# A change to a kernel

A Trainium2 kernel in Tile. Each change is traced through the code before it is run; then its result is given, and at the end why.

## The inputs

From the reference program:

~~~python
D_MODEL = 1024
BATCH = 1
SEQ = 256
DEPTH = 1
HEAD_DIM = 64
ROT_DIM = HEAD_DIM // 4
ROPE_THETA = 500000.0
NORM_EPS = 1e-6
NEG_INF = -1e30
BIG = 1e30
A_HEADS = 8
A_BLOCK = 256
A_TOPK = 3
A_QBLOCK = 64
B_HEADS = 8
B_KV_HEADS = 2
B_GROUP = B_HEADS // B_KV_HEADS
CMP_LEN = 32
CMP_STRIDE = 16
CMP_HIDDEN = 256
SLC_BLOCK = 64
SLC_TOPN = 16
WINDOW = 512
B_QBLOCK = 64
PEER_HEADS = 8
PEER_NKEYS = 128
PEER_N = PEER_NKEYS * PEER_NKEYS
PEER_QDIM = 256
PEER_HALF = PEER_QDIM // 2
PEER_TOPK = 16
PEER_CHUNK = 128
A_WIDTH = A_HEADS * HEAD_DIM
B_WIDTH = B_HEADS * HEAD_DIM
B_KV_WIDTH = B_KV_HEADS * HEAD_DIM
N_BRANCH = 2
IN_COLS = 3 * A_WIDTH + B_WIDTH + 6 * B_KV_WIDTH + 3 * B_HEADS + N_BRANCH * D_MODEL
DEPTH_2 = 2
CHUNK = 64
MEM_LEN = 256
SGU_BLOCK = 128
A_GROUPS = 4
A_WIDTH_2 = D_MODEL // 2
A_GROUP_DIM = A_WIDTH_2 // A_GROUPS
POOL_WINDOWS = (2, 4, 8, 16)
B_WIDTH_2 = D_MODEL // 2
B_GROUP_DIM = B_WIDTH_2 // len(POOL_WINDOWS)
C_WIDTH = D_MODEL
CONV_K = 3
def setup_inputs(seed=0):
    out = dict(first_inputs(seed))
    for name, value in second_inputs(seed + 1).items():
        if name != "x":
            out[name + "_2"] = value
    return out
def setup_inputs(seed=0):
    import zlib
    import numpy as np
    out = dict(_drawn_inputs(seed))
    spreads = {}
    factors = {'b_merge': 3.157,
     'a_q_g': 4.745,
     'a_k_g': 4.021,
     'b_q_g': 4.045,
     'b_kc_g': 6.275,
     'b_ks_g': 5.648,
     'b_kw_g': 5.597,
     'cmp_pos_k': 4.902,
     'cmp_k_b1': 8.0,
     'cmp_k_b2': 8.0,
     'cmp_v_b1': 5.91,
     'cmp_v_b2': 3.634,
     'sgu_ln_g_2': 7.22,
     'sgu_ln_b_2': 25.642,
     'sgu_b_2': 3.167,
     'ffn_conv_b_2': 8.0,
     'pool_scale_2': 3.466}
    for name, (base, spread) in spreads.items():
        noise = np.random.default_rng([zlib.crc32(name.encode()), seed]).standard_normal(out[name].shape)
        drawn = base * np.exp(spread * noise) if base else spread * noise
        out[name] = __import__('jax').numpy.asarray(drawn.astype(out[name].dtype))
    for name, factor in factors.items():
        out[name] = (out[name] * factor).astype(out[name].dtype)
    return out
~~~

## The kernel

This version passes the check below. Parts that the changes do not touch are left out, as marked.

~~~python
from contextlib import ExitStack, contextmanager
import numpy as np
import concourse.bass as bass
import concourse.tile as tile
from concourse import mybir
from concourse._compat import with_exitstack
F32 = mybir.dt.float32
F32R = mybir.dt.float32r
BF16 = mybir.dt.bfloat16
U32 = mybir.dt.uint32
AF = mybir.ActivationFunctionType
ALU = mybir.AluOpType
AX = mybir.AxisListType
PSUM = bass.MemoryType.PSUM
D = 1024
S = 256
NT = 2
KD = D // 128
HD = 64
FF = 2816
MF = FF // 128
ALPHA = (2 * 2) ** 0.25
BIG_NEG = -1e30
PN = 6
FS = 2
LOWEST = -3.0e38
SCALE = HD ** -0.5
# ... lines 28 to 34 stand in the diff
):
    SECTIONS[_name] = _pos
    _pos += _n
N_STREAM = _pos
# ... lines 39 to 45 stand in the diff
    _pos += _n
N_COLS = _pos
# ... lines 48 to 54 stand in the diff
):
    ROWS[_name] = (_pos, _n)
    _pos += _n
N_ROWS = _pos
CST = {}
_pos = 0
for _name, _n in (
    ("ident", 128), ("cmask", 256), ("iota", 128), ("iota16", 16),
    ("rcos", 32), ("rsin", 32), ("kmask", 32), ("kany", 2), ("bdmask", 8), ("sel", 128),
):
    CST[_name] = (_pos, _n)
    _pos += _n
N_CST = _pos
SMALL = {}
_pos = 0
for _name, _n in (
# ... lines 71 to 75 left out
def _shape_constants():
    c = np.zeros((128, N_CST), np.float32)
    def put(name, a):
        o, n = CST[name]
        c[:, o:o + n] = np.asarray(a, np.float32).reshape(128, n)
    p = np.arange(128)
    put("ident", np.eye(128))
    m = np.zeros((128, 256), np.float32)
    m[:, 128:] = np.where(p[None, :] <= p[:, None], 0.0, BIG_NEG)
    put("cmask", m)
    put("iota", np.broadcast_to(p, (128, 128)))
    put("iota16", np.broadcast_to(np.arange(16), (128, 16)))
# ... lines 88 to 90 left out
    put("rcos", np.concatenate([cos, cos], 1).reshape(NT, 128, 16).transpose(1, 0, 2))
    put("rsin", np.concatenate([-sin, sin], 1).reshape(NT, 128, 16).transpose(1, 0, 2))
    n = np.arange(16)
    tok = np.arange(S)
    ok = (n[None, :] < 15) & (16 * n[None, :] + 31 <= tok[:, None])
    put("kmask", np.where(ok, 0.0, BIG_NEG).reshape(NT, 128, 16).transpose(1, 0, 2))
    put("kany", ok.any(1).reshape(NT, 128).T)
    put("bdmask", (p[:, None] // 16 == np.arange(8)[None, :]) & (p[:, None] % 16 < 15))
    sel = np.zeros((128, 2, 64), np.float32)
    for lp in range(2):
        sel[2 * np.arange(64) + lp, lp, np.arange(64)] = 1.0
    put("sel", sel)
    s = np.arange(S)[:, None]
    t = np.arange(S)[None, :]
    band = np.zeros((4, S, S), np.float32)
    for g, w in enumerate((2, 4, 8, 16)):
        cnt = np.minimum(t + 1, w).astype(np.float32)
        band[g] = np.where((s <= t) & (s > t - w), np.float32(1) / cnt, 0).astype(np.float32)
        band[g] -= np.eye(S, dtype=np.float32)
    band = np.ascontiguousarray(band.reshape(4, NT, 128, S).transpose(2, 1, 0, 3))
    return c, band
def _layout(inp):
    g = {k: np.asarray(v) for k, v in inp.items()}
    st = np.empty((N_STREAM, 128, 1024), np.float32)
    def kn(w, n):
        k, cols = w.shape[0] // 128, w.shape[1] // n
        return w.reshape(k, 128, cols, n).transpose(2, 1, 0, 3)
    def put(name, tiles, at=0):
        tiles = tiles.reshape(-1, 128, 1024)
        o = SECTIONS[name] + at
        st[o:o + len(tiles)] = tiles
    def ts(w):
        k = w.shape[0] // 128
# ... lines 124 to 138 stand in the diff
    put("about", ts(g["ab_w_out_2"][0]))
    cin = kn(g["c_w_in_2"][0], 128).reshape(3, 8, 128, 8, 128).transpose(1, 0, 2, 3, 4)
    put("cin", cin)
    put("cout", ts(g["c_w_out_2"][0]))
    for l in range(2):
        put(f"xq{l}", kn(g["xa_wq_2"][l], 128))
        put(f"xk{l}", kn(g["xa_wkv_2"][l][:, :D], 128))
        put(f"xv{l}", ts(g["xa_wkv_2"][l][:, D:]))
        put(f"xo{l}", ts(g["xa_wo_2"][l]))
        fu = kn(g["ffn_w_up_2"][l], 128).reshape(2, MF, 128, KD, 128).transpose(1, 0, 2, 3, 4)
        put(f"fu{l}", fu)
        put(f"fd{l}", g["ffn_w_down_2"][l])
    cols = np.empty((128, N_COLS), np.float32)
    def col(name, a):
        o, n = COLS[name]
# ... lines 154 to 159 stand in the diff
    col("pscale", g["pool_scale_2"])
    col("cconv", g["c_conv_w_2"])
    for l in range(2):
        col(f"fconv{l}", g["ffn_conv_w_2"][l])
        col(f"fcb{l}", g["ffn_conv_b_2"][l])
    rows = np.empty((N_ROWS,), np.float32)
# ... lines 166 to 172 stand in the diff
    row("cvb2", g["cmp_v_b2"])
    row("sgug", g["sgu_ln_g_2"])
    row("sgub", g["sgu_ln_b_2"])
    for l in range(2):
        for a, b in (("mix", "mix"), ("xa", "xa"), ("ff", "ffn")):
            row(f"{a}g{l}", g[f"ln_{b}_g_2"][l])
            row(f"{a}b{l}", g[f"ln_{b}_b_2"][l])
    small = np.empty((128, N_SMALL), np.float32)
    def sm(name, a):
        o, n = SMALL[name]
        small[:, o:o + n] = a.reshape(128, n)
    for a in "kv":
        sm("pos" + a, g[f"cmp_pos_{a}"][0].reshape(16, 128).T)
        sm("cw2" + a, g[f"cmp_{a}_w2"][0].reshape(2, 128, 64).transpose(1, 0, 2))
    u = g["peer_u"][0].reshape(64, 2, 128, 8, 128).transpose(0, 4, 1, 3, 2)
    cst, band = _shape_constants()
    out = {
        "x": g["x"][0], "mem": g["mem_2"][0], "stream": st.reshape(N_STREAM // 2, 2, 128, 1024),
        "u": u, "v": g["peer_v"][0].reshape(64, 2, 128, 1024),
        "cols": cols, "rows": rows.reshape(1, N_ROWS), "small": small, "cst": cst, "band": band,
        "wkg": w[:, 2560:2840].reshape(2, 4, 128, 280).transpose(2, 0, 1, 3),
        "keys": np.concatenate([g["peer_k1"][0].T, g["peer_k2"][0].T], 1),
        "sgu": g["sgu_w_2"][0].transpose(2, 0, 1), "poolw": g["pool_w_2"][0].transpose(1, 0, 2),
    }
    return {k: np.ascontiguousarray(a) for k, a in out.items()}
IN_SHAPES = {
    "x": (S, D), "mem": (S, D), "stream": (N_STREAM // 2, 2, 128, 1024), "u": (64, 128, 2, 8, 128),
    "v": (64, 2, 128, 1024), "cols": (128, N_COLS), "rows": (1, N_ROWS), "small": (128, N_SMALL),
# ... lines 201 to 205 left out
class Side:
    def __init__(self, *gens):
        self.gens = list(gens)
    def add(self, *gens):
        self.gens.extend(gens)
# ... lines 211 to 220 left out
class Builder:
    STEP = 1
    def __init__(self, ctx, tc, ins, dbg=None):
# ... lines 224 to 230 left out
    def pool(self, name, bufs=1, ctx=None, **kw):
        return (ctx or self.ctx).enter_context(self.tc.tile_pool(name=name, bufs=bufs, **kw))
    def t(self, pool, shape, dt=F32, tag=None, bufs=None):
        self.n += 1
        kw = {}
        if tag is not None:
            kw["tag"] = tag
        if bufs is not None:
            kw["bufs"] = bufs
        return pool.tile(list(shape), dt, name=f"{tag or 't'}_{self.n}", **kw)
    def dbg(self, name, ap):
        if name in self.dbg_out:
            self.nc.sync.dma_start(self.dbg_out[name], ap)
    def ps(self, tag="t"):
        return self.t(self.psum, [128, 512], F32, tag=tag, bufs={"acc": 4, "f": 2, "t": 2}[tag])
    def split_into(self, hi, lo, src, scale=None, lo_engine=None):
        nc = self.nc
        if scale is None:
            nc.scalar.activation(hi, src, AF.Copy)
            (lo_engine or nc.vector).tensor_tensor(lo, src, hi, op=ALU.subtract)
        else:
            nc.scalar.activation(hi, src, AF.Copy, scale=scale)
            nc.vector.scalar_tensor_tensor(lo, src, scale, hi, op0=ALU.mult, op1=ALU.subtract)
    def split(self, pool, src, shape, tag, bufs=None, scale=None):
        hi = self.t(pool, shape, F32R, tag=tag + "h", bufs=bufs)
        lo = self.t(pool, shape, F32R, tag=tag + "l", bufs=bufs)
        self.split_into(hi, lo, src, scale)
        return hi, lo
    def mm3(self, out, lhs, rhs, start, stop, **kw):
        mm = self.nc.tensor.matmul
        mm(out, lhs[0], rhs[0], start=start, stop=False, **kw)
        mm(out, lhs[0], rhs[1], start=False, stop=False, **kw)
        mm(out, lhs[1], rhs[0], start=False, stop=stop, **kw)
# ... lines 264 to 270 left out
    def wsplit(self, src, shape=None, own=False):
        pool, tag, bufs = (self.lw, "z", 4) if own else (self.wpool, "w", 3)
# ... lines 273 to 281 left out
        self.split_into(hi, lo, src, lo_engine=eng)
# ... lines 283 to 286 left out
    def w(self, sec, i, shape, own=False):
        i += SECTIONS[sec]
        r = self.raw(("s", i // 2), self.ins["stream"][i // 2].rearrange("j p n -> p j n"))
        return self.wsplit(r[:, i % 2], shape, own)
    def row(self, pool, name, tag, bufs=None, part=None):
        o, k = ROWS[name]
        if part is not None:
            o, k = o + part.start, part.stop - part.start
        r = self.t(pool, [128, k], F32, tag=tag, bufs=bufs)
        self.nc.scalar.dma_start(r, self.ins["rows"][0:1, o:o + k].to_broadcast([128, k]))
        return r
    def col(self, name, i):
        o, _ = COLS[name]
        return self.cols[:, o + i:o + i + 1]
# ... lines 301 to 311 left out
    def transpose_split(self, src, hi, lo, n, t, scale=None, colgain=None, k0=0):
        nc = self.nc
        for c in range(0, n, 4):
            m = min(4, n - c)
            p = self.ps()
            pv = p.rearrange("p (a b) -> p a b", b=128)[:, :m]
            for j in range(m):
                nc.tensor.transpose(pv[:, j], src[:, (c + j) * 128:(c + j + 1) * 128], self.ident)
            dh = hi[:, k0 + c:k0 + c + m, t * 128:(t + 1) * 128]
            dl = lo[:, k0 + c:k0 + c + m, t * 128:(t + 1) * 128]
            if colgain is not None:
                o, _ = COLS[colgain]
                tmp = self.t(self.tmp, [128, 4, 128], F32, tag="tsplit", bufs=2)
                nc.vector.tensor_tensor(
                    tmp[:, :m], pv,
                    self.cols[:, o + c:o + c + m, None].to_broadcast([128, m, 128]), op=ALU.mult)
                pv = tmp[:, :m]
            self.split_into(dh, dl, pv, scale)
    def transpose(self, src, dst, n, t, k0=0, engine=None):
        nc = self.nc
        for c in range(0, n, 4):
            m = min(4, n - c)
            p = self.ps()
            pv = p.rearrange("p (a b) -> p a b", b=128)[:, :m]
            for j in range(m):
                nc.tensor.transpose(pv[:, j], src[:, (c + j) * 128:(c + j + 1) * 128], self.ident)
            self.copy(dst[:, k0 + c:k0 + c + m, t * 128:(t + 1) * 128], pv, engine)
    def copy(self, dst, src, engine=None):
        if engine is self.nc.vector:
            self.nc.vector.tensor_copy(dst, src)
        else:
            self.nc.scalar.activation(dst, src, AF.Copy)
    def new_xT(self):
        hi = self.t(self.xtp, [128, KD, S], F32R, tag="xTh")
        lo = self.t(self.xtp, [128, KD, S], F32R, tag="xTl")
        return hi, lo
    def gemm_tok_gen(self, ps, xT, sec, i0, nk, kx=0, kt=2, order=None):
        order = order or list(range(nk // kt))
        for i in order:
            w = self.w(sec, i0 + i, kt)
            for j in range(kt):
                for t in range(NT):
                    n = w[0].shape[2]
                    self.mm3(ps[t][:, :n],
                             [a[:, kx + i * kt + j, t * 128:(t + 1) * 128] for a in xT],
                             [a[:, j, :] for a in w],
                             i == order[0] and j == 0, i == order[-1] and j == kt - 1)
            yield
    def gemm_tok(self, *a, **kw):
        for _ in self.gemm_tok_gen(*a, **kw):
            pass
    def gemm_ln(self, yT, sec, ln):
        ps = [self.ps("acc") for _ in range(NT)]
# ... lines 365 to 367 left out
        ps = [self.ps("acc") for _ in range(NT)]
# ... lines 369 to 376 left out
    def gemm_feat(self, out, xT, w):
        for k in range(KD):
            self.mm3(out, [a[:, k, :] for a in w], [a[:, k, :] for a in xT], k == 0, k == KD - 1)
# ... lines 380 to 389 left out
    def ln_stats(self, pool, src, n, tag):
        nc = self.nc
        st = self.t(pool, [128, n // 512, 6], F32, tag=tag + "st")
# ... lines 393 to 398 left out
    def ln_apply(self, dst, src, mv, r, g, b, pool, n, tag):
        nc = self.nc
        for c in range(0, n, 512):
            tmp = self.t(pool, [128, 512], F32, tag=tag + "tm")
# ... lines 403 to 406 left out
class ResidualNorm:
    def __init__(self, K, x, name, layer, out=None):
        self.K, self.x, self.out = K, x, out
# ... lines 410 to 412 left out
        self.st = [None] * NT
        self.xT = None
    def part(self, t, c, ps):
        K, nc = self.K, self.K.nc
        if self.r[t] is None:
            self.r[t] = K.t(K.tmp, [128, D], F32, tag="lnr", bufs=2)
            self.st[t] = K.t(K.gb, [128, 2, 6], F32, tag="lnst", bufs=2)
        sl = slice(c * 512, (c + 1) * 512)
        nc.vector.scalar_tensor_tensor(self.r[t][:, sl], self.x[t][:, sl], ALPHA, ps,
                                       op0=ALU.mult, op1=ALU.add)
        nc.vector.bn_stats(self.st[t][:, c], self.r[t][:, sl])
    def finish(self, t):
        K, nc = self.K, self.K.nc
        if self.xT is None and self.out is None:
            self.xT = K.new_xT()
        mv = K.t(K.gb, [128, 2], F32, tag="lnmv", bufs=2)
        nc.vector.bn_aggr(mv, self.st[t].rearrange("p a b -> p (a b)"))
        rs = K.rsqrt(K.gb, mv[:, 1:2], 1, 1.0, 1e-5, "ln")
        y = self.x[t]
        for c in range(2):
            sl = slice(c * 512, (c + 1) * 512)
            K.ln_apply(y[:, sl], self.r[t][:, sl], mv, rs, self.g[:, sl], self.b[:, sl], K.gb, 512, "ln")
            if self.out is not None:
                K.nc.sync.dma_start(self.out[t * 128:(t + 1) * 128, sl], y[:, sl])
            else:
                K.transpose_split(y[:, sl], *self.xT, 4, t, k0=4 * c)
def attention_block(K, x):
    nc, tc = K.nc, K.tc
    with ExitStack() as ctx:
        K.tmp = K.pool("tmp1", 2, ctx)
        P = K.pool("p1", 1, ctx)
        c1 = ExitStack()
        P2 = K.pool("p1b", 2, c1)
        hT = K.new_xT()
        MARK('rms1')
        K.rms_T(K.tmp, x, "norm1", hT)
# ... lines 449 to 455 stand in the diff
        side = Side()
        def norm_rope(t, h0, n, gain):
            q = QK[t][:, h0:h0 + n]
            ms = K.t(P2, [128, n], F32, tag="qms")
            sq = K.t(P2, [128, 8, HD], F32, tag="qsq")[:, :n]
            nc.scalar.activation(sq, q, AF.Square)
            nc.vector.tensor_reduce(ms, sq, axis=AX.X, op=ALU.add)
            r = K.rsqrt(P2, ms, n, 1.0 / HD, 1e-6, f"qn{n}")
            yield
            nc.vector.tensor_tensor(q, q, r[:, :, None].to_broadcast([128, n, HD]), op=ALU.mult)
            if len(gain) == 1:
                nc.gpsimd.tensor_tensor(q, q, hg[:, gain[0]:gain[0] + 1, :].to_broadcast([128, n, HD]),
                                        op=ALU.mult)
            else:
                g4 = hg[:, gain[0]:gain[-1] + 1, None, :].to_broadcast([128, 2, n // 2, HD])
                nc.gpsimd.tensor_tensor(q.rearrange("p (a b) d -> p a b d", a=2),
# ... lines 472 to 476 left out
            nc.gpsimd.tensor_tensor(a, q[:, :, 0:16], cc.to_broadcast([128, n, 16]), op=ALU.mult)
            nc.gpsimd.tensor_tensor(b[:, :, 0:8], q[:, :, 8:16],
                                    ss[:, :, 0:8].to_broadcast([128, n, 8]), op=ALU.mult)
            nc.gpsimd.tensor_tensor(b[:, :, 8:16], q[:, :, 0:8],
                                    ss[:, :, 8:16].to_broadcast([128, n, 8]), op=ALU.mult)
            nc.gpsimd.tensor_tensor(q[:, :, 0:16], a, b, op=ALU.add)
            yield
            K.transpose(q.rearrange("p h d -> p (h d)"), QKT, n // 2, t, k0=h0 // 2)
            yield
        def compress(which, result):
# ... lines 487 to 490 left out
            pv = p[:, 0:256].rearrange("p (g s) -> p g s", g=2)
# ... lines 492 to 498 left out
            R = K.t(P2, [128, 16, 2, 16], F32, tag="cR")
            nc.gpsimd.memset(R, 0.0)
            o, _ = SMALL["pos" + which]
# ... lines 502 to 526 left out
            for m in range(2):
                nc.scalar.activation(hid[:, m], hv[:, m], AF.Gelu_apprx_tanh,
                                     bias=K.col(f"c{which}b1", m))
            o2, _ = SMALL["cw2" + which]
            w2 = K.small[:, o2:o2 + 128].rearrange("p (m d) -> p m d", m=2)
            b2 = K.row(P, f"c{which}b2", "cb2" + which)
            if which == "k":
# ... lines 534 to 540 left out
                nc.vector.tensor_tensor(kc[0:16], p2[0:16, 0:128].rearrange("p (g d) -> p g d", g=2),
                                        b2[0:16, None, :].to_broadcast([16, 2, HD]), op=ALU.add)
                yield
                ks = K.t(P2, [128, 2, HD], F32, tag="kcs")
                nc.vector.tensor_tensor(ks[0:16], kc[0:16], kc[0:16], op=ALU.mult)
                ms = K.t(P2, [128, 2], F32, tag="kcm")
                nc.vector.tensor_reduce(ms[0:16], ks[0:16], axis=AX.X, op=ALU.add)
                v = K.t(P2, [128, 2], F32, tag="kcv")
                nc.vector.tensor_scalar(v[0:16], ms[0:16], 1.0 / HD, 1e-6, op0=ALU.mult, op1=ALU.add)
                r = K.t(P2, [128, 2], F32, tag="kcr")
                nc.gpsimd.tensor_tensor(r[0:16], v[0:16], K.mhalf[0:16].to_broadcast([16, 2]), op=ALU.pow)
                yield
                nc.vector.tensor_tensor(kc[0:16], kc[0:16],
                                        r[0:16, :, None].to_broadcast([16, 2, HD]), op=ALU.mult)
                kg = K.row(P, "kcg", "kcg")
                nc.vector.tensor_tensor(kc[0:16], kc[0:16],
                                        kg[0:16, None, :].to_broadcast([16, 2, HD]), op=ALU.mult)
                yield
                p3 = K.ps()
                nc.tensor.transpose(p3[:, 0:16], kc[0:16].rearrange("p g d -> p (g d)"),
                                    K.ident[0:16, 0:16])
                kt = K.t(P, [128, 16], F32, tag="kcT")
                K.copy(kt, p3[:, 0:16])
                result.append(kt)
                yield
                return
            rep = K.t(P2, [128, 2, 2, 4, 16], F32, tag="crep", bufs=1)
            nc.vector.tensor_copy(
                rep, hid.rearrange("p m (g n) -> p m g n", g=2)[:, :, :, None, :].to_broadcast(
                    [128, 2, 2, 4, 16]))
            yield
            p2 = K.ps()
            for m in range(2):
                nc.tensor.matmul(p2[:, 0:64], rep[:, m].rearrange("p g r n -> p (g r n)"), w2[:, m],
# ... lines 575 to 584 stand in the diff
            for _ in K.gemm_tok_gen(ps, hT, "win", pos, 8, kt=kt):
                side.step(K.STEP)
            return ps
        MARK('qkv')
        kres, vres = [], []
        ps = gemm(0)
        for t in range(NT):
            nc.scalar.activation(BK[t], ps[t][:, 0:256], AF.Copy)
            nc.scalar.activation(QK[t][:, 24:26].rearrange("p h d -> p (h d)"), ps[t][:, 256:384], AF.Copy)
            VS[t] = K.t(P, [128, 128], F32, tag=f"vs{t}")
            K.copy(VS[t], ps[t][:, 384:512], nc.vector)
        side.add(compress("k", kres))
        ps = [K.ps("acc") for _ in range(NT)]
        raw = K.t(K.wpool, [128, 2, 1120], F32, tag="wraw", bufs=3)
        nc.sync.dma_start(raw, K.ins["wkg"])
        for i in range(2):
            w = [K.t(K.wpool, [128, 1120], F32R, tag=g, bufs=3) for g in ("whi", "wlo")]
            K.split_into(w[0], w[1], raw[:, i])
            w = [a.rearrange("p (k n) -> p k n", k=4) for a in w]
            for j in range(4):
                for t in range(NT):
                    K.mm3(ps[t][:, 0:280], [a[:, 4 * i + j, t * 128:(t + 1) * 128] for a in hT],
                          [a[:, j, :] for a in w], i + j == 0, i == 1 and j == 3)
            side.step(2)
        for t in range(NT):
            nc.scalar.activation(QK[t][:, 26:28].rearrange("p h d -> p (h d)"), ps[t][:, 0:128], AF.Copy)
            VW[t] = K.t(P, [128, 128], F32, tag=f"vw{t}")
            K.copy(VW[t], ps[t][:, 128:256], nc.vector)
            th = K.t(P2, [128, 24], F32, tag="th")
            nc.scalar.activation(th, ps[t][:, 256:280], AF.Tanh, scale=0.5)
            nc.vector.tensor_scalar(GB[t].rearrange("p h j -> p (h j)"), th, 0.5, 0.5,
                                    op0=ALU.mult, op1=ALU.add)
        side.add(compress("v", vres))
        side.add(*[norm_rope(t, 24, 4, (3, 4)) for t in range(NT)])
        for c in range(3):
            MARK(f'qkv{c}')
            ps = gemm(4 + 4 * c)
            for t in range(NT):
                src = ps[t].rearrange("p (h d) -> p h d", d=HD)
                dst = QK[t][:, 8 * c:8 * c + 8]
                if c == 2:
                    dst = dst.rearrange("p (i s) d -> p s i d", s=2)
                    src = src.rearrange("p (s i) d -> p s i d", s=2)
                nc.scalar.activation(dst, src, AF.Copy)
            side.add(*[norm_rope(t, 8 * c, 8, (c,)) for t in range(NT)])
        MARK('av')
        ps = gemm(16)
        for t in range(NT):
            VA[t] = K.t(P, [128, 512], F32, tag=f"va{t}")
            K.copy(VA[t], ps[t], nc.vector if t else None)
        side.drain()
        kcT, vbd = kres[0], vres[0]
# ... lines 637 to 676 stand in the diff
                        nc.tensor.matmul(pv[:, j], QKT[s * 64:(s + 1) * 64, q0 + i, t * 128:(t + 1) * 128],
                                         QKT[s * 64:(s + 1) * 64, k_of(i), 0:nkey],
                                         start=False, stop=True, skip_group_check=True)
                    mx = K.t(P2, [128, nh], F32, tag=f"mx{nh}")
                    nc.vector.tensor_reduce(mx, pv, axis=AX.X, op=ALU.max)
                    nb = K.t(P2, [128, nh], F32, tag=f"nb{nh}")
# ... lines 683 to 720 stand in the diff
        def compressed(t):
            st = {}
            def scores():
                mx = K.t(P2, [128, 8], F32, tag="cmx")
                e = K.t(P2, [128, 8, 16], F32, tag="ce")
                mk = K.kmask_bf.rearrange("p (t n) -> p t n", t=NT)[:, t, None, :]
                for s in range(2):
                    ps = K.ps("acc")
                    pv = ps[:, 0:64].rearrange("p (h n) -> p h n", n=16)
                    nc.tensor.matmul(pv, K.ident_bf, mk.to_broadcast([128, 4, 16]), start=True,
                                     stop=False, skip_group_check=True)
                    for i in range(4):
                        nc.tensor.matmul(pv[:, i], QKT[s * 64:(s + 1) * 64, 8 + i, t * 128:(t + 1) * 128],
                                         kcT[s * 64:(s + 1) * 64, :], start=False, stop=True,
                                         skip_group_check=True)
                    mxs = mx[:, 4 * s:4 * s + 4]
                    nc.vector.tensor_reduce(mxs, pv, axis=AX.X, op=ALU.max)
                    nc.vector.tensor_tensor(e[:, 4 * s:4 * s + 4], pv,
                                            mxs[:, :, None].to_broadcast([128, 4, 16]), op=ALU.subtract)
                nc.scalar.activation(e, e, AF.Exp, scale=SCALE)
                sums = K.t(P2, [128, 8], F32, tag="csum")
                nc.vector.tensor_reduce(sums, e, axis=AX.X, op=ALU.add)
                c = K.t(P2, [128, 8], F32, tag="ccf")
# ... lines 744 to 775 stand in the diff
            if i < n:
                stages[i][0]()
            if 1 <= i <= n:
                stages[i - 1][1]()
            if i >= 2:
# ... lines 781 to 812 stand in the diff
            K.gemm_tok(ps, mT, "wout", n * 4, 8)
            for t in range(NT):
                sl = slice(n * 512, (n + 1) * 512)
                nc.vector.tensor_tensor(x1[t][:, sl], x[t][:, sl], ps[t], op=ALU.add)
        K.dbg("x1a", x1[0])
        K.dbg("x1b", x1[1])
    return x1
def mem_transposed(K, pool, pool2, tag):
    nc = K.nc
    mT = (K.t(pool, [128, KD, S], F32R, tag="mTh"), K.t(pool, [128, KD, S], F32R, tag="mTl"))
    for t in range(NT):
        m = K.t(pool2, [128, D], F32, tag=tag)
        nc.sync.dma_start(m, K.ins["mem"][t * 128:(t + 1) * 128, :])
        K.transpose_split(m, mT[0], mT[1], KD, t)
    return mT
def mem_keys(K, pool2, mT, layer, tag, own=False):
    nc = K.nc
    for m in range(0, KD, 2):
        ps = K.ps(tag)
        v = ps.rearrange("p (j n) -> p j n", j=2)
        for j in range(2):
            K.gemm_feat(v[:, j], mT, K.w(f"xk{layer}", m + j, 8, own))
            if j == 0:
                yield
# ... lines 837 to 839 left out
        yield
def mem_values(K, pool2, mT, layer, tag):
    nc = K.nc
    for n in range(2):
        ps = [K.ps(tag) for _ in range(NT)]
        yield from K.gemm_tok_gen(ps, mT, f"xv{layer}", n * 4, 8)
# ... lines 846 to 850 left out
def peer_block(K, x1):
# ... lines 852 to 857 left out
    with ExitStack() as ctx:
        P = K.pool("p2", 1, ctx)
        P2 = K.pool("p2b", 2, ctx)
# ... lines 861 to 863 left out
        with ExitStack() as c2:
# ... lines 865 to 868 left out
            R = K.pool("p2r", 1, c2)
# ... lines 870 to 883 left out
            mT = mem_transposed(K, R, R, "mem")
# ... lines 885 to 922 left out
            for t in range(NT):
# ... lines 924 to 939 left out
                dv = K.t(R2, [128, 8, 16], F32, tag="dv")
# ... lines 941 to 943 left out
                sm = K.t(R2, [128, 8], F32, tag="gsm")
# ... lines 945 to 950 left out
                for j in range(2):
# ... lines 952 to 955 left out
                    for h0 in (0, 4):
                        eq = K.t(R, [128, 64, 16], F32, tag=f"eq{j}")
                        sl = slice(h0 * 16, h0 * 16 + 64)
# ... lines 959 to 967 left out
                pt = K.ps()
                for j in range(3):
                    nc.tensor.transpose(pt[:, j * 128:(j + 1) * 128], srcs[j], K.ident)
                sl = slice(t * 128, (t + 1) * 128)
# ... lines 972 to 983 left out
        def build_gates(half):
# ... lines 985 to 991 left out
            for t0 in range(0, S, 8):
                ps = K.ps()
                pv = ps.rearrange("p (t n) -> p t n", t=8)
# ... lines 995 to 1012 left out
        def expert_in(b):
            ps = K.ps("f")
            pv = ps.rearrange("p (j n) -> p j n", j=2)
# ... lines 1016 to 1023 left out
        acc = [[K.ps("acc") for _ in range(2)] for _ in range(NT)]
# ... lines 1025 to 1039 left out
        for _ in build_gates(0):
# ... lines 1041 to 1049 left out
        for _ in expert_in(AHEAD):
# ... lines 1051 to 1057 left out
        for t in range(NT):
            for n in range(2):
                sl = slice(n * 512, (n + 1) * 512)
# ... lines 1061 to 1064 left out
def mixer_ab(K, x, xT):
    nc = K.nc
    ln = ResidualNorm(K, x, "mix", 0)
    with ExitStack() as ctx:
        P = K.pool("ab", 1, ctx)
        P2 = K.pool("ab2", 2, ctx)
# ... lines 1071 to 1075 left out
        bd = K.t(P, [128, NT, 4, S], F32, tag="band")
# ... lines 1077 to 1079 left out
        yT = (K.t(P, [128, KD, S], F32R, tag="yTh"), K.t(P, [128, KD, S], F32R, tag="yTl"))
        U, V, XB = [], [], []
        for c in (1, 2, 0):
            ps = [K.ps("acc") for _ in range(NT)]
# ... lines 1084 to 1097 left out
            if c == 2:
                for g in range(4):
# ... lines 1100 to 1103 left out
                    pT = K.t(P2, [128, S], F32, tag="plT")
# ... lines 1105 to 1110 left out
        for t in range(NT):
# ... lines 1112 to 1116 left out
            for g in range(4):
                sl = slice(g * 128, (g + 1) * 128)
                nc.vector.scalar_tensor_tensor(ya[:, sl], ps[:, sl], K.col("sgub", g), U[t][:, sl],
                                               op0=ALU.add, op1=ALU.mult)
# ... lines 1121 to 1123 left out
def mixer_c(K, x, xT):
    nc = K.nc
    ln = ResidualNorm(K, x, "mix", 1)
    with ExitStack() as ctx:
        P = K.pool("mc", 1, ctx)
        P2 = K.pool("mc2", 2, ctx)
        yT = (K.t(P, [128, KD, S], F32R, tag="yTh"), K.t(P, [128, KD, S], F32R, tag="yTl"))
# ... lines 1131 to 1150 left out
def cross(K, x, xT, layer):
    nc = K.nc
    ln = ResidualNorm(K, x, "xa", layer)
    with ExitStack() as ctx:
        P = K.pool(f"xa{layer}", 1, ctx)
# ... lines 1156 to 1159 left out
        P2 = K.pool(f"xab{layer}", 2, ctx)
        qT = K.t(P, [128, KD, S], F32, tag="qT")
        yT = (K.t(P, [128, KD, S], F32R, tag="yTh"), K.t(P, [128, KD, S], F32R, tag="yTl"))
        sc = 1.0 / 16.0
        pT = {}
# ... lines 1165 to 1170 left out
        def probs(hp, t):
            if t == 0:
                pT[hp] = K.t(P2, [128, 4, S], F32, tag="pT")
            ps = K.ps("acc")
            pv = ps.rearrange("p (h n) -> p h n", h=2)
# ... lines 1176 to 1184 left out
            sums = K.t(P2, [128, 2], F32, tag="xsm")
            e = K.t(P2, [128, 2, S], F32, tag="xe", bufs=4)
            for hh in range(2):
                nc.scalar.activation(e[:, hh], pv[:, hh], AF.Exp, bias=nb[:, hh:hh + 1], scale=sc,
                                     accum_out=sums[:, hh:hh + 1])
            rs = K.t(P2, [128, 2], F32, tag="xrs")
# ... lines 1191 to 1217 left out
def ffn(K, x, xT, layer, out=None):
# ... lines 1219 to 1221 left out
    with ExitStack() as ctx:
        P2 = K.pool(f"ff{layer}", 2, ctx)
        acc = [[K.ps("acc") for _ in range(2)] for _ in range(NT)]
        def up(m):
# ... lines 1226 to 1264 left out
    K = Builder(ctx, tc, ins, dbg)
    K.cp = K.pool("cp")
    K.psum = K.pool("ps", 4, space=PSUM)
    K.xres = K.pool("xres", 2)
# ... lines 1269 to 1272 left out
    K.kv = [[K.t(dram, [128, 2 * D], F32, tag=f"kv{l}{j}") for j in range(2)] for l in range(2)]
    K.consts = K.t(K.cp, [128, N_CST], F32, tag="cst")
    nc.scalar.dma_start(K.consts, ins["cst"])
    K.cols = K.t(K.cp, [128, N_COLS], F32, tag="cols")
    nc.scalar.dma_start(K.cols, ins["cols"])
    K.small = K.t(K.cp, [128, N_SMALL], F32, tag="small")
    nc.scalar.dma_start(K.small, ins["small"])
    K.ident = K.cst("ident")
    K.mhalf = K.t(K.cp, [128, 1], F32, tag="mhalf")
    nc.vector.memset(K.mhalf, -0.5)
    K.wpool = K.pool("w", 3)
    K.xtp = K.pool("xt", 1)
    K.ident_bf = K.t(K.cp, [128, 128], BF16, tag="identb")
    nc.vector.tensor_copy(K.ident_bf, K.ident)
    K.cmask_bf = K.t(K.cp, [128, 256], BF16, tag="cmaskb")
    nc.vector.tensor_copy(K.cmask_bf, K.cst("cmask"))
    K.kmask_bf = K.t(K.cp, [128, 32], BF16, tag="kmaskb")
# ... lines 1290 to 1292 left out
    K.tmp = K.pool("tmp3", 2)
# ... lines 1294 to 1298 left out
    K.gb = K.pool("gb", 1)
    K.lw = K.pool("lw", 4)
    K.fill = Side(mem_keys(K, K.gb, mem_transposed(K, K.gb, K.tmp, "lnr"), 1, "f", own=True))
# ... lines 1302 to 1305 left out
        K.pool_next = PN
# ... lines 1307 to 1309 left out
        K.pool_next = PN
# ... lines 1311 to 1315 left out
        K.pool_next = PN
# ... lines 1317 to 1328 left out
~~~

## The check

Each version is built for the chip and then run in the instruction-level simulator with its race detector on. The run must end, and the outputs must be finite and agree with the reference within bounds. A version can fail by a data race, a semaphore race, a deadlock, NaN or inf, wrong values, a read of memory that it has not written, or a refusal by the build. The simulator fills memory that was never written with NaN and refuses most reads of bytes that still belong to an earlier tile. Tile gives a tile its slot at its first write; tiles of one tag take their slots in the order in which the code first writes them, while other ready work may be reordered; a deadlock over slots is found when the kernel is built.

## Change 1, to the kernel above

~~~diff
--- before.py
+++ after.py
@@ -28,7 +28,7 @@
 SECTIONS = {}
 _pos = 0
 for _name, _n in (
-    ("win", 36), ("cw1k", 4), ("cw1v", 4), ("up", 8), ("wout", 8), ("wq", 16),
+    ("win", 20), ("wmg", 16), ("cw1k", 4), ("cw1v", 4), ("up", 8), ("wout", 8), ("wq", 16),
     ("abin", 12), ("about", 8), ("cin", 24), ("cout", 8),
     ("xq0", 8), ("xk0", 8), ("xv0", 8), ("xo0", 8), ("fu0", 44), ("fd0", 22),
     ("xq1", 8), ("xk1", 8), ("xv1", 8), ("xo1", 8), ("fu1", 44), ("fd1", 22),
@@ -39,7 +39,7 @@
 COLS = {}
 _pos = 0
 for _name, _n in (
-    ("norm1", 8), ("norm2", 8), ("ckb1", 2), ("cvb1", 2), ("sgub", 4), ("pscale", 4),
+    ("norm1", 8), ("norm2", 8), ("ckb1", 2), ("bmerge", 16), ("cvb1", 2), ("sgub", 4), ("pscale", 4),
     ("cconv", 24), ("fconv0", 66), ("fconv1", 66), ("fcb0", 22), ("fcb1", 22),
 ):
     COLS[_name] = (_pos, _n)
@@ -48,7 +48,7 @@
 ROWS = {}
 _pos = 0
 for _name, _n in (
-    ("bmerge", 2048), ("hgain", 5 * 64), ("kcg", 64), ("ckb2", 64), ("cvb2", 64),
+    ("hgain", 5 * 64), ("kcg", 64), ("ckb2", 64), ("cvb2", 64),
     ("sgug", 512), ("sgub", 512),
     ("mixg0", 1024), ("mixb0", 1024), ("xag0", 1024), ("xab0", 1024), ("ffg0", 1024), ("ffb0", 1024),
     ("mixg1", 1024), ("mixb1", 1024), ("xag1", 1024), ("xab1", 1024), ("ffg1", 1024), ("ffb1", 1024),
@@ -124,15 +124,12 @@
         a = kn(w, 512)
         return a.reshape(a.shape[0], 128, k // 2, 2, 512).transpose(0, 2, 1, 3, 4)
     w = g["w_in"][0]
-    order = [2048, 0, 512, 1536, 1024, 2840, 3352, 3864, 4376]
-    at = 0
-    for c0 in order:
-        put("win", ts(w[:, c0:c0 + 512]), at)
-        at += 4
+    for i, c0 in enumerate((2048, 0, 512, 1536, 1024)):
+        put("win", ts(w[:, c0:c0 + 512]), 4 * i)
+    put("wmg", kn(w[:, 2840:], 128))
     for nm, key in (("cw1k", "cmp_k_w1"), ("cw1v", "cmp_v_w1")):
         put(nm, g[key][0].reshape(4, 4, 128, 256).transpose(0, 2, 1, 3))
-    ua, ub = ts(g["w_up_a"][0]), ts(g["w_up_b"][0])
-    put("up", np.concatenate([ua, ub], 1))
+    put("up", np.concatenate([kn(g["w_up_a"][0], 128), kn(g["w_up_b"][0], 128)], 2))
     put("wout", ts(g["w_out"][0]))
     put("wq", kn(g["peer_wq"][0], 128))
     put("abin", ts(g["ab_w_in_2"][0]))
@@ -154,6 +151,7 @@
         cols[:, o:o + n] = a.reshape(n, 128).T
     col("norm1", g["norm1_g"])
     col("norm2", g["norm2_g"])
+    col("bmerge", g["b_merge"])
     col("ckb1", g["cmp_k_b1"])
     col("cvb1", g["cmp_v_b1"])
     col("sgub", g["sgu_b_2"])
@@ -166,7 +164,6 @@
     def row(name, a):
         o, n = ROWS[name]
         rows[o:o + n] = a.reshape(n)
-    row("bmerge", g["b_merge"])
     row("hgain", np.concatenate([g[k][0] for k in ("a_q_g", "a_k_g", "b_q_g", "b_ks_g", "b_kw_g")]))
     row("kcg", g["b_kc_g"])
     row("ckb2", g["cmp_k_b2"])
@@ -449,7 +446,7 @@
         hg = K.row(P, "hgain", "hg").rearrange("p (h d) -> p h d", d=HD)
         QK = [K.t(P, [128, 28, HD], F32, tag=f"qk{t}") for t in range(NT)]
         BK = [K.t(P, [128, 256], F32, tag=f"bk{t}") for t in range(NT)]
-        TG = [K.t(P, [128, 2048], F32, tag=f"tg{t}") for t in range(NT)]
+        TG = K.t(P, [128, 16, S], F32, tag="tg")
         GB = [K.t(P, [128, 8, 3], F32, tag=f"gb{t}") for t in range(NT)]
         VA, VS, VW = ([None] * NT for _ in range(3))
         QKT = K.t(P, [128, 14, S], F32, tag="qkt")
@@ -575,10 +572,10 @@
                                  start=m == 0, stop=m == 1)
             vr = K.t(P2, [128, HD], F32, tag="vr")
             nc.vector.tensor_tensor(vr, p2[:, 0:64], b2, op=ALU.add)
-            bd = K.t(P2, [128, 8, HD], F32, tag="vbd", bufs=1)
+            bd = K.t(P, [128, 8, HD], F32, tag="vbd")
             nc.vector.tensor_tensor(bd, vr[:, None, :].to_broadcast([128, 8, HD]),
                                     K.cst("bdmask")[:, :, None].to_broadcast([128, 8, HD]), op=ALU.mult)
-            result.append(K.split(P, bd.rearrange("p h d -> p (h d)"), [128, 512], "vbds"))
+            result.append(bd.rearrange("p h d -> p (h d)"))
             yield
         def gemm(pos, n=4, kt=2, tag="acc"):
             ps = [K.ps(tag) for _ in range(NT)]
@@ -637,40 +634,43 @@
         K.dbg("qk0", QK[0])
         c1.close()
         P2 = K.pool("p1c", 2, ctx)
+        o, _ = COLS["bmerge"]
+        hb = K.t(P, [128, 16], F32, tag="hb")
+        nc.vector.tensor_scalar(hb, K.cols[:, o:o + 16], 0.5, None, op0=ALU.mult)
         def merge_gates():
-            for c in range(4):
-                ps = [K.ps("f") for _ in range(NT)]
-                yield from K.gemm_tok_gen(ps, hT, "win", 20 + 4 * c, 8)
-                bm = K.row(P2, "bmerge", "bm", part=slice(c * 512, (c + 1) * 512))
-                for t in range(NT):
-                    z = K.t(P2, [128, 512], F32, tag="z")
-                    nc.vector.tensor_tensor(z, ps[t], bm, op=ALU.add)
-                    nc.scalar.activation(TG[t][:, c * 512:(c + 1) * 512], z, AF.Tanh, scale=0.5)
+            for c in range(0, 16, 2):
+                ps = K.ps("f")
+                v = ps.rearrange("p (j n) -> p j n", j=2)
+                for j in range(2):
+                    K.gemm_feat(v[:, j], hT, K.w("wmg", c + j, 8))
+                    nc.scalar.activation(TG[:, c + j], v[:, j], AF.Tanh, scale=0.5, bias=hb[:, c + j:c + j + 1])
+                    yield
         side.add(merge_gates())
-        Y = [K.t(P, [128, D], F32, tag=f"qk{t}") for t in range(NT)]
-        def apply(out, coef, dst, accumulate):
-            ov = out.rearrange("p (h d) -> p h d", d=HD)
-            cb = coef[:, :, None].to_broadcast([128, 8, HD])
-            dv = dst.rearrange("p (h d) -> p h d", d=HD)
-            if not accumulate:
-                nc.vector.tensor_tensor(dv, ov, cb, op=ALU.mult)
-            else:
-                tmp = K.t(P2, [128, 8, HD], F32, tag="otmp")
-                nc.vector.tensor_tensor(tmp, ov, cb, op=ALU.mult)
-                nc.gpsimd.tensor_tensor(dv, dv, tmp, op=ALU.add)
+        yT = (K.t(P, [128, KD, S], F32R, tag="yTh"), K.t(P, [128, KD, S], F32R, tag="yTl"))
         stages = []
-        def causal(t, name, q0, k_of, v_of, head_of, finish):
+        YT = {}
+        def weigh(pt, e, coef):
+            nc.tensor.matmul(pt, e, coef, start=True, stop=True, skip_group_check=True)
+        def collect(t, br, h, lhs, rhs, first, last):
+            s, i = h % 2, h // 2
+            nc.tensor.matmul(YT[t, br][s * 64:(s + 1) * 64, i * 128:(i + 1) * 128], lhs, rhs,
+                             start=first, stop=last, skip_group_check=True)
+        def done(t, br):
+            p = YT.pop((t, br)).rearrange("p (k n) -> p k n", k=4)
+            sl = slice(t * 128, (t + 1) * 128)
+            K.split_into(yT[0][:, 4 * br:4 * br + 4, sl], yT[1][:, 4 * br:4 * br + 4, sl], p)
+        def causal(t, br, q0, k_of, v_of, head_of, gate, first, last):
             nh = 4 // (t + 1)
             nkey = 128 * (t + 1)
             st = {}
             def scores(g0):
                 def f():
-                    if g0 == 0:
-                        st["sums"] = K.t(P2, [128, 8], F32, tag="sm")
+                    sums = K.t(P2, [128, nh], F32, tag=f"sm{nh}")
                     ps = K.ps("acc")
                     pv = ps.rearrange("p (h k) -> p h k", h=nh)
-                    mk = K.cmask_bf[:, 128 * (1 - t):256]
-                    nc.tensor.matmul(pv, K.ident_bf, mk[:, None, :].to_broadcast([128, nh, nkey]),
+                    mk = K.cmask_bf[:, 128:256]
+                    nc.tensor.matmul(pv[:, :, 128 * t:], K.ident_bf,
+                                     mk[:, None, :].to_broadcast([128, nh, 128]),
                                      start=True, stop=False, skip_group_check=True)
                     for j in range(nh):
                         s, i = divmod(g0 + j, 4)
@@ -683,38 +683,41 @@
                     nc.vector.tensor_scalar(nb, mx, -SCALE, None, op0=ALU.mult)
                     e = K.t(P2, [128, nh, nkey], F32, tag="e", bufs=3)
                     for j in range(nh):
-                        h = head_of(g0 + j)
                         nc.scalar.activation(e[:, j], pv[:, j], AF.Exp, bias=nb[:, j:j + 1], scale=SCALE,
-                                             accum_out=st["sums"][:, h:h + 1])
-                    st["e", g0] = e
+                                             accum_out=sums[:, j:j + 1])
+                    c = K.t(P2, [128, nh], F32, tag=f"cf{nh}")
+                    nc.vector.reciprocal(c, sums)
+                    if gate is not None:
+                        nc.vector.tensor_tensor(c, c, GB[t][:, g0:g0 + nh, gate], op=ALU.mult)
+                    dg = K.t(P2, [128, nh, 128], F32, tag="dg", bufs=3)
+                    nc.vector.tensor_tensor(dg, K.ident[:, None, :].to_broadcast([128, nh, 128]),
+                                            c[:, :, None].to_broadcast([128, nh, 128]), op=ALU.mult)
+                    st["e", g0] = e, dg
                 return f
             def turn(g0):
                 def f():
-                    e = st.pop(("e", g0))
+                    e, dg = st.pop(("e", g0))
                     pt = K.ps()
                     ptv = pt.rearrange("p (a b) -> p a b", b=128)
                     for j in range(nh):
                         for kt in range(t + 1):
-                            nc.tensor.transpose(ptv[:, j * (t + 1) + kt],
-                                                e[:, j, kt * 128:(kt + 1) * 128], K.ident)
+                            weigh(ptv[:, j * (t + 1) + kt], e[:, j, kt * 128:(kt + 1) * 128], dg[:, j])
                     st["p", g0] = K.t(P2, [128, 4, 128], F32, tag="pT")
                     K.copy(st["p", g0], ptv, nc.vector)
                 return f
             def values(g0):
                 def f():
-                    if g0 == 0:
-                        st["out"] = K.ps("acc")
+                    if first and g0 == 0:
+                        YT[t, br] = K.ps("acc")
                     pT = st.pop(("p", g0))
-                    for j in range(nh):
-                        h = head_of(g0 + j)
+                    heads = [head_of(g0 + j) for j in range(nh)]
+                    for j, h in enumerate(heads):
                         for kt in range(t + 1):
-                            nc.tensor.matmul(st["out"][:, h * 64:(h + 1) * 64], pT[:, j * (t + 1) + kt],
-                                             v_of(kt, h), start=kt == 0, stop=kt == t,
-                                             skip_group_check=True)
-                    if g0 + nh == 8:
-                        r = K.t(P2, [128, 8], F32, tag="rs")
-                        nc.vector.reciprocal(r, st["sums"])
-                        finish(st["out"], r)
+                            head = first and kt == 0 and g0 == 0 and h % 2 not in [x % 2 for x in heads[:j]]
+                            collect(t, br, h, v_of(kt, h), pT[:, j * (t + 1) + kt], head,
+                                    last and kt == t)
+                    if last and g0 + nh == 8:
+                        done(t, br)
                 return f
             for g0 in range(0, 8, nh):
                 stages.append((scores(g0), turn(g0), values(g0)))
@@ -744,32 +747,27 @@
                 nc.vector.reciprocal(c, sums)
                 nc.vector.tensor_tensor(c, c, GB[t][:, :, 0], op=ALU.mult)
                 nc.vector.tensor_scalar(c, c, K.cst("kany")[:, t:t + 1], None, op0=ALU.mult)
-                st["e"], st["c"] = e, c
+                nc.vector.tensor_tensor(e, e, c[:, :, None].to_broadcast([128, 8, 16]), op=ALU.mult)
+                st["e"] = e
             def turn():
                 pt = K.ps()
                 nc.tensor.transpose(pt[:, 0:128], st["e"].rearrange("p h n -> p (h n)"), K.ident)
-                st["p"] = K.split(P2, pt[:, 0:128], [128, 128], "cpT")
+                st["p"] = K.t(P2, [128, 128], F32, tag="cpT")
+                K.copy(st["p"], pt[:, 0:128], nc.vector)
             def values():
-                out = K.ps("acc")
-                K.mm3(out, st["p"], vbd, True, True)
-                apply(out, st["c"], Y[t][:, 512:1024], True)
+                for i in range(4):
+                    nc.tensor.matmul(YT[t, 1][:, i * 128:(i + 1) * 128], vbd[:, i * 128:(i + 1) * 128],
+                                     st["p"], start=False, stop=False, skip_group_check=True)
             stages.append((scores, turn, values))
-        def finish_a(t):
-            return lambda out, r: apply(out, r, Y[t][:, 0:512], False)
-        def finish_b(t, b):
-            def f(out, r):
-                c = K.t(P2, [128, 8], F32, tag="bcf")
-                nc.vector.tensor_tensor(c, r, GB[t][:, :, 1 + b], op=ALU.mult)
-                apply(out, c, Y[t][:, 512:1024], b > 0)
-            return f
         for t in range(NT):
-            causal(t, "a", 0, lambda i: 4 + i, lambda kt, h: VA[kt][:, h * 64:(h + 1) * 64],
-                   lambda j: (j % 4) * 2 + j // 4, finish_a(t))
+            causal(t, 0, 0, lambda i: 4 + i, lambda kt, h: VA[kt][:, h * 64:(h + 1) * 64],
+                   lambda j: (j % 4) * 2 + j // 4, None, True, True)
             for b, (kk, V) in enumerate(((12, VS), (13, VW))):
-                causal(t, "b", 8, lambda i, kk=kk: kk,
+                causal(t, 1, 8, lambda i, kk=kk: kk,
                        lambda kt, h, V=V: V[kt][:, (h // 4) * 64:(h // 4) * 64 + 64],
-                       lambda j: j, finish_b(t, b))
-            compressed(t)
+                       lambda j: j, 1 + b, b == 0, b == 1)
+                if b == 0:
+                    compressed(t)
         MARK('attn')
         n = len(stages)
         for i in range(n + 2):
@@ -781,32 +779,20 @@
                 stages[i - 2][2]()
             side.step(1)
         side.drain()
-        K.dbg("y0", Y[0])
-        K.dbg("y1", Y[1])
         MARK('up')
-        yT = K.new_xT()
-        for t in range(NT):
-            K.transpose_split(Y[t], yT[0], yT[1], 8, t)
-        M = [K.t(P, [128, D], F32, tag=f"qk{t}") for t in range(NT)]
-        mT = None
-        for n in range(2):
-            pa = [K.ps("acc") for _ in range(NT)]
-            K.gemm_tok(pa, yT, "up", n * 4, 4)
-            pb = [K.ps("f") for _ in range(NT)]
-            K.gemm_tok(pb, yT, "up", n * 4 + 2, 4, kx=4)
-            for t in range(NT):
-                m1 = K.t(P2, [128, 512], F32, tag="z")
-                m2 = K.t(P2, [128, 512], F32, tag="otmp")
-                sl = slice(n * 512, (n + 1) * 512)
-                nc.vector.scalar_tensor_tensor(m1, TG[t][:, sl], 1.0, pa[t], op0=ALU.add, op1=ALU.mult)
-                nc.vector.scalar_tensor_tensor(m2, TG[t][:, D + n * 512:D + (n + 1) * 512], 1.0, pb[t],
-                                               op0=ALU.add, op1=ALU.mult)
-                nc.gpsimd.tensor_tensor(M[t][:, sl], m1, m2, op=ALU.add)
+        mT = K.new_xT()
+        for m in range(KD):
+            ps = K.ps("f")
+            v = ps.rearrange("p (j n) -> p j n", j=2)
+            w = K.w("up", m, 8)
+            for k in range(KD):
+                K.mm3(v[:, k // 4], [a[:, k] for a in w], [a[:, k] for a in yT], k % 4 == 0, k % 4 == 3)
+            mm = [K.t(P2, [128, S], F32, tag=f"mm{j}") for j in range(2)]
+            for j in range(2):
+                nc.vector.scalar_tensor_tensor(mm[j], TG[:, 8 * j + m], 1.0, v[:, j], op0=ALU.add, op1=ALU.mult)
+            nc.gpsimd.tensor_tensor(mm[0], mm[0], mm[1], op=ALU.add)
+            K.split_into(mT[0][:, m], mT[1][:, m], mm[0], 0.5)
         MARK('wout')
-        mT = K.new_xT()
-        for c in range(2):
-            for t in range(NT):
-                K.transpose_split(M[t][:, c * 512:], mT[0], mT[1], 4, t, scale=0.5, k0=4 * c)
         x1 = x
         for n in range(2):
             ps = [K.ps("acc") for _ in range(NT)]
~~~

### Trace

1. The hunks in order.
- SECTIONS: "win" 36 becomes "win" 20 plus "wmg" 16; the total and the even offsets stay.
- COLS gains "bmerge" 16; ROWS loses it.
- `_layout`: five "win" groups; "wmg" and "up" in `kn(.., 128)` form; `col("bmerge")`.
- `TG` becomes one [128, 16, 256] tile.
- `vbd` becomes plain fp32 in pool `P`.
- New `hb`; `merge_gates` is feature-major on tag "f"; `yT` in `P` with tags "yTh" and "yTl"; `Y` and `apply` go; helpers `weigh`, `collect`, `done`.
- `scores`: narrower mask matmul, per-stage `sums`, `c`, and `dg` (bufs 3).
- `turn` uses `weigh`; `values` writes the "acc" tile `YT[t, br]`.
- `compressed`: `e` scaled by `c`; four matmuls into `YT[t, 1]`; moved between b=0 and b=1.
- "up" is rewritten feature-major into `mT`.

2. Layout. `w[:, 2840:]` has 4888 − 2840 = 2048 columns, so 16 tiles of [128, 8, 128], matching "wmg" 16. "up": each `kn` gives (8, 128, 4, 128); joined on axis 2 it is (8, 128, 8, 128), with k 0-3 from w_up_a and k 4-7 from w_up_b. The calls `gemm(0)`, 4, 8, 12 and 16 stay within the 20 "win" tiles. `col("bmerge")` puts b_merge[c·128+p] at column c, the feature order of `TG[:, c]`.

3. `merge_gates`. tanh(0.5·z + `hb`) with `hb` = 0.5·b equals the old tanh(0.5·(z+b)). `hb` is written before the generator first steps. In one "f" bank, j=0 writes columns 0:256 and reaches its last matmul before j=1 starts. The Trainium skill, page "PSUM — Partial Sum Buffer", states that a start clears the written-bits of the bank on the quadrants written and leaves the data. The activation of j=0 therefore reads intact sums. Sixteen yields fill `TG[:, 0..15]`.

4. Mask matmul. t=0: nh=4, `pv[:, :, 0:]` is the whole bank, the same as the old `128*(1-t):256` slice. t=1: nh=2, nkey=256, and the mask goes only to columns 128:256 and 384:512 with `start=True`. Do the score matmuls with `start=False` add onto stale data in columns 0:128 and 256:384? The start cleared the bank's bits on all four quadrants, and a strided output sets bits only on the columns it addresses. The score matmul overwrites there and adds to the mask on the diagonal block. The old mask was 0.0 in those columns, so the scores are equal.

5. Softmax and `weigh`. `sums[:, j]` is written for every j < nh before the reciprocal, and each sum is at least 1. `weigh` gives eᵀ·diag(c): pt[key, token] = e[token, key]·c[token], with SBUF fp32 operands and 128 output columns. Four single matmuls each use `start=True` on disjoint columns, and none accumulates. For branch B `head_of(j) = j`, so `GB[t][:, g0:g0+nh, gate]` is the right head; branch A passes `gate` None. `e` and `dg` live from `scores` at i to `turn` at i+1, within 3 buffers.

6. Branch B, t=0, b=0, g0=0. heads = [0, 1, 2, 3]. `collect` places h at partitions (h%2)·64 and columns (h//2)·128. `head` is true for h=0 (partitions 0-63) and h=1 (partitions 64-127), which are different quadrants. h=2 and h=3 find cleared bits and overwrite columns 128:256; g0=4 fills 256:512. `compressed` then adds over all 128 partitions: `vbd[:, i*128:(i+1)*128]` holds heads 2i and 2i+1, the layout of `collect`. b=1 adds on set bits. For t=1, heads = [0, 1] at g0=0 also cover both parities. Branch B is sound.

7. Branch A, t=0. `head_of = (j % 4) * 2 + j // 4` gives heads [0, 2, 4, 6] at g0=0 and [1, 3, 5, 7] at g0=4. At g0=0: h=0 has `head` true, s=0, and clears quadrants 0-1 only. h=2, 4, 6 have parity 0 already in the list and overwrite correctly. At g0=4 the term `g0 == 0` is false, so all four odd heads write partitions 64-127 with `start=False`. No matmul with a start touches quadrants 2-3 of `YT[0, 0]`. For t=1 the groups are [0,2], [4,6], [1,3], [5,7], and only h=0 at kt=0 starts. The same gap appears.

8. What do quadrants 2-3 of that bank hold? `YT[0, 0] = K.ps("acc")` is a tag with 4 slots. The four `gemm` calls after the first, two tiles each, wrote [128, 512] outputs over all partitions, so each slot they used has set bits. The same PSUM page states that bits stay set until the next start covering that bank and quadrant, and that a matmul without a start adds where the bit is set. Order of first writes after `gemm(16)`'s two tiles: scores 0 (i=0), scores 1 (i=1), scores 2 (i=2), then `YT[0, 0]` (i=2, `values(0)`). Whichever slot it gets last held a projection or a score tile, with all 512 columns written. At i=3 the odd heads are added onto that content.

9. How does this surface? The old content is either a projection, finite and of ordinary size, or scores with the mask value −1e30 above the diagonal. Neither is NaN, since the slot was written. `done(0, 0)` reads bytes that this tile's matmuls did write, so the engine read is of its own tile. `split_into` keeps −1e30 finite in fp32. Through "up" and "wout" the size stays near 1e30. A later square of such a value would pass 3.4e38; the lines of `rms_T` and `rsqrt` are left out, so that path is not followed. Whether the simulator counts an accumulate onto an earlier tile's bytes as a read, the Trainium skill does not say. What the printed lines show is 256 of the 512 branch A features wrong for both token tiles.

10. "acc" slots. Stages for t=0: A 0-1, B0 2-3, compressed 4, B1 5-6. `YT[0,0]` lives from i=2 to i=3; `YT[0,1]` from i=4 to i=8. At i=4 `compressed.scores` takes two tiles, each released by its own reduce and subtract. With one `YT` held, three slots remain, and score tiles are freed by ScalarE and VectorE work that needs no later matmul. For t=1, `YT[1,0]` lives i=9 to 12 and `YT[1,1]` i=13 to 21, never both. No cycle forms.

11. "up". `mT = K.new_xT()` reuses the slot of `hT`, whose last readers are in `merge_gates`, drained before. `yT` now lies in `P`, fully written by four `done` calls. Group j=0 ends at k=3 before k=4 starts j=1. Each `scalar_tensor_tensor` has one PSUM input; the GpSimd add reads SBUF only. The 0.5 scale is kept.

12. Space. `P` gains `yT`, 2 × 8192 = 16384 bytes per partition; `vbd` 2048 replaces the two split halves of 4096. In "p1c", `dg` adds 6144 and "mm" 4096, while "z", "otmp" and "bm" free 12288. Net growth in `P` is about 14 KiB; the total cannot be formed, as pools and tiles are left out.

13. Weighing. The missing start for odd heads of branch A (steps 7 and 8) holds on every schedule, because every "acc" slot carries set bits. The expected result is finite output that misses the reference. An overflow from −1e30 content or a refusal of the stale accumulate is possible, and a space refusal at build is possible but unshown. The forecast is wrong values.

Verdict before the run: it gives wrong values (chance of passing: 4 in 100).

### Result

The version read memory that it had not written, or went out of bounds.

~~~text
RuntimeError: Attempt to read data for psum tensor acc_261_1157 (id: 40) accessed memory that's potentially conflicting with
  - acc_145_715 (line 237, id: 23)
~~~

## Trying a fix

Steps 7 and 8 found this fault. `acc_261_1157` (id 40) is likely `YT[0, 0]`, and `acc_145_715` (id 23, allocated at line 237) an earlier "acc" tile. The repair tried here gives branch A's first odd head, h=1, the start for its own quadrants.

~~~diff
--- before.py
+++ after.py
@@ -714,5 +714,5 @@
                     for j, h in enumerate(heads):
                         for kt in range(t + 1):
-                            head = first and kt == 0 and g0 == 0 and h % 2 not in [x % 2 for x in heads[:j]]
+                            head = first and kt == 0 and h < 2
                             collect(t, br, h, v_of(kt, h), pT[:, j * (t + 1) + kt], head,
                                     last and kt == t)
~~~

Heads 0 and 1 come first in their parity in both branches and for both token tiles, so each half of the partitions gets exactly one start, before its other heads. The start of h=1 clears bits on partitions 64-127 only and leaves the even sums alone. The remaining risk is a later fault hidden so far, above all the narrowed mask matmul at t=1, whose uncovered columns rely on cleared bits. The build already passed, so space is no concern. Chance of passing: 85 in 100.

The patched version passed the check.

The pass confirms that a start on h=1 removes the refusal, and that the narrowed mask at t=1 and the rest of the change also meet the check; the patched version was not run on a chip. The patch cures the fault: it changes one start condition, adds no ordering and gives up nothing of the change. Which tiles the two names stood for stays a likely reading, which the pass does not settle.

## Why change 1 failed

The rule is that of the Trainium skill, page "PSUM — Partial Sum Buffer": a start clears written-bits only on the quadrants it writes, and a matmul without one adds where the bit is set. Before the change `start=kt == 0` gave every head its own start.

By the same page a chip would return wrong sums for the four odd heads with no error (not run).

The trace in hindsight. Steps 7 and 8 reached the cause. Step 9 misjudged how it surfaces. It tested only the final reader: "`done(0, 0)` reads bytes that this tile's matmuls did write". It then left open whether an accumulate onto an earlier tile's bytes counts as a read. Step 13 named the refusal of the stale accumulate only as possible and forecast that the run would reach the comparison.

Step 8 had already placed the add at i=3, before `done`. An add needs the old value, and the check states that the simulator "refuses most reads of bytes that still belong to an earlier tile". Those two facts point to a refused read; wrong values describe the chip, not this check.

The space refusal raised in step 13 did not occur, and the patched version allocates the same tiles. The −1e30 overflow raised in steps 9 and 13 was not reported; it could only follow from the same missing start and goes with it.

To carry over. When several heads share one PSUM tile by partition ranges, list the heads of each loop group and check that the first matmul into each 32-partition quadrant of a reused slot has `start=True`, or that the tile's bytes were first set to zero. If neither holds and the bits are set, count the add as a read of the earlier tile's bytes, which this simulator refuses before any output is compared.
